# A change to a kernel

A Trainium2 kernel in Tile. Each change is traced through the code before it is run; then its result is given, and at the end why.

## The inputs

From the reference program:

~~~python
D_MODEL = 1024
BATCH = 1
SEQ = 256
DEPTH = 2
MEM_LEN = 256
RNN_WIDTH = D_MODEL
RNN_BLOCKS = 4
RNN_BLOCK = RNN_WIDTH // RNN_BLOCKS
CONV_WIDTH = 4
LRU_C = 8.0
HEAD_DIM = 64
N_Q_HEADS = D_MODEL // HEAD_DIM
N_KV_HEADS = 2
GROUP = N_Q_HEADS // N_KV_HEADS
ATTN_WIDTH = N_Q_HEADS * HEAD_DIM
KV_WIDTH = N_KV_HEADS * HEAD_DIM
WINDOW = 128
BLOCK = 128
ROPE_THETA = 500000.0
ROT_DIM = HEAD_DIM // 4
IN_COLS = 2 * RNN_WIDTH + ATTN_WIDTH + 2 * KV_WIDTH + 2 * D_MODEL
CROSS_HEADS = 4
CROSS_HEAD_DIM = D_MODEL // CROSS_HEADS
CROSS_WIDTH = CROSS_HEADS * CROSS_HEAD_DIM
D_FF = -(-8 * D_MODEL // (3 * 256)) * 256
LN_EPS = 1e-5
DEEPNORM_ALPHA = (2 * DEPTH) ** 0.25
DEEPNORM_BETA = (8 * DEPTH) ** -0.25
NEG_INF = -1e30
D_ATTN = 512
ATTN_HEADS = 4
ATTN_QK_DIM = 64
ATTN_V_DIM = 128
Q_BLOCK = 128
REL_BUCKETS = 32
REL_MAX_DISTANCE = 128
SUBLN_EPS = 1e-5
D_HYENA = 512
HYENA_ORDER = 2
HYENA_SHORT_CONV = 3
N_DIRS = 2
FILTER_BANDS = 16
FILTER_WIDTH = 64
def setup_inputs(seed=0):
    out = dict(first_inputs(seed))
    for name, value in second_inputs(seed + 1).items():
        if name != "x":
            out[name + "_2"] = value
    return out
def setup_inputs(seed=0):
    import zlib
    import numpy as np
    out = dict(_drawn_inputs(seed))
    spreads = {}
    factors = {'conv_b': 2.744,
     'b_rg': 64.0,
     'b_ig': 57.977,
     'sinks': 8.0,
     'conv_b_2': 8.0,
     'flt_b1_2': 6.696,
     'flt_b2_2': 6.033,
     'flt_b3_2': 4.144,
     'flt_freq_2': 8.0}
    for name, (base, spread) in spreads.items():
        noise = np.random.default_rng([zlib.crc32(name.encode()), seed]).standard_normal(out[name].shape)
        drawn = base * np.exp(spread * noise) if base else spread * noise
        out[name] = __import__('jax').numpy.asarray(drawn.astype(out[name].dtype))
    for name, factor in factors.items():
        out[name] = (out[name] * factor).astype(out[name].dtype)
    return out
~~~

## The kernel

This version passes the check below. Parts that the changes do not touch are left out, as marked.

~~~python
import math
from types import SimpleNamespace
from contextlib import ExitStack
import numpy as np
import concourse.bass as bass
import concourse.tile as tile
from concourse import mybir
from concourse.masks import make_identity
from concourse._compat import with_exitstack
F32 = mybir.dt.float32
F32R = mybir.dt.float32r
AF = mybir.ActivationFunctionType
ALU = mybir.AluOpType
AX = mybir.AxisListType.X
PSUM = bass.MemoryType.PSUM
P = 128
D = 1024
KD = D // P
S = 256
TB = S // P
DEPTH = 2
D_FF = 2816
ALPHA = (2 * DEPTH) ** 0.25
LN_EPS = 1e-5
NEG = -1e30
MAGIC = 12582912.0
TWO_PI_A = 6.28125
TWO_PI_B = float(np.float32(0.0019350051879882812))
TWO_PI_C = 2.0 * math.pi - TWO_PI_A - TWO_PI_B
PI_LIM = 3.1415925
MAN = dict(engines={mybir.EngineType.PE, mybir.EngineType.SP})
NW = 3
NSLOT = 33
NTMP = 6
NKEEP = 5
L_LN = 2700.0
L_TX = 0.0
# ... lines 38 to 72 left out
class Chunk:
    def __init__(self, srcs, a, b, by_col, fns, hold=False):
        self.srcs, self.a, self.b, self.by_col, self.fns, self.hold = srcs, a, b, by_col, fns, hold
        self.raw = None
class Co:
    def __init__(self, gen, ready):
        self.gen, self.ready, self.done, self.done_t = gen, ready, False, 0.0
class Net:
    def __init__(self, ctx, tc, a):
        self.tc, self.nc, self.a = tc, tc.nc, a
        self.const = ctx.enter_context(tc.tile_pool(name="const", bufs=1))
        self.wraw = ctx.enter_context(tc.tile_pool(name="wraw", bufs=2))
        self.wspl = ctx.enter_context(tc.tile_pool(name="wspl", bufs=NW))
        self.slots = ctx.enter_context(tc.tile_pool(name="slots", bufs=NSLOT))
        self.sm = ctx.enter_context(tc.tile_pool(name="sm", bufs=2))
        self.ps = ctx.enter_context(tc.tile_pool(name="ps", bufs=4, space=PSUM))
        self.pa = ctx.enter_context(tc.tile_pool(name="pa", bufs=4, space=PSUM))
        self.dr = ctx.enter_context(tc.tile_pool(name="dr", bufs=1, space=bass.MemoryType.DRAM))
        self.n = 0
        self.t = 0.0
        self.chains, self.bg = [], []
        nc = self.nc
        self.ident = self.const.tile([P, P], F32, name="ident")
        make_identity(nc, self.ident)
        self.mhalf = self.const.tile([P, 4], F32, name="mhalf")
        nc.vector.memset(self.mhalf, -0.5)
    def spawn(self, gen, bg=False):
        co = Co(gen, self.t)
        (self.bg if bg else self.chains).append(co)
        return co
    def advance(self, co, pool):
        try:
            lat = next(co.gen)
            co.ready = self.t + (lat or 0.0)
        except StopIteration as e:
            co.done, co.done_t = True, self.t + (e.value or 0.0)
            pool.remove(co)
    def pump(self):
        while True:
            due = [c for c in self.chains if c.ready <= self.t]
            if not due:
                return
            self.advance(due[0], self.chains)
    def idle(self, until=None):
        for c in self.bg:
            if c.ready <= self.t:
                self.advance(c, self.bg)
                return
        nxt = [c.ready for c in self.chains + self.bg if c.ready > self.t]
        if until is not None:
            nxt.append(until)
        self.t = max(self.t, min(nxt))
    def wait(self, co):
        while not co.done:
            if any(c.ready <= self.t for c in self.chains):
                self.pump()
            elif co in self.bg and co.ready <= self.t:
                self.advance(co, self.bg)
            else:
                self.idle()
        while self.t < co.done_t:
            if any(c.ready <= self.t for c in self.chains):
                self.pump()
            else:
                self.idle(co.done_t)
    def run_stream(self, gen):
        items, halves = [], []
        state = {"end": False}
        def pull():
            while not state["end"]:
                try:
                    it = next(gen)
                except StopIteration:
                    state["end"] = True
                    return
                items.append(it)
                if isinstance(it, Chunk):
                    halves.extend([(it, 0), (it, 1)])
                    return
        dma_next, split_next = 0, 0
        chunks = []
        def dma_one():
            nonlocal dma_next
            while len(halves) // 2 <= dma_next and not state["end"]:
                pull()
            if dma_next >= len(halves) // 2:
                return
            c = halves[2 * dma_next][0]
            c.raw = self.wraw.tile([P, c.a, c.b], F32, tag="raw", name=self.nm("raw"))
            for sel, s in c.srcs:
                self.nc.sync.dma_start(c.raw if sel is None else c.raw[:, sel, :], s)
            dma_next += 1
        def split_one():
# ... lines 166 to 175 left out
            hi = self.wspl.tile([P] + shape, F32R, tag="wh", name=self.nm("wh"))
            lo = self.wspl.tile([P] + shape, F32R, tag="wl", name=self.nm("wl"))
# ... lines 178 to 207 left out
    def nm(self, s):
        self.n += 1
        return f"{s}_{self.n}"
    def slot(self, name, shape, dt=F32):
        return self.slots.tile([P] + list(shape), dt, tag="slot", name=self.nm(name))
    def hl(self, name, shape):
        return self.slot(name + "h", shape, F32R), self.slot(name + "l", shape, F32R)
    def fmt(self, name, n=2, dt=F32):
        return [self.slot(name, [4, S], dt) for _ in range(n)]
    def fmhl(self, name, n=2):
        return self.fmt(name + "h", n, F32R), self.fmt(name + "l", n, F32R)
    @staticmethod
    def pr(t, j):
        return t[j // 2][:, (j % 2) * 2:(j % 2) * 2 + 2, :]
    @staticmethod
    def ch(t, k):
        return t[k // 4][:, k % 4, :]
    def ch2(self, t, k, s=slice(None)):
        return self.ch(t[0], k)[:, s], self.ch(t[1], k)[:, s]
    def pr2(self, t, j):
        return self.pr(t[0], j), self.pr(t[1], j)
    def pst(self, shape, name="ps"):
        t = self.ps.tile([P, 512], F32, tag="ps", name=self.nm(name))
        return self.view(t, shape)
    def pch(self, shape, name="pc"):
        t = self.pa.tile([P, 512], F32, tag="pa", name=self.nm(name))
        return self.view(t, shape)
    def tmp(self, shape, name="s", dt=F32):
        t = self.sm.tile([P, 520], dt, tag="tmp", name=self.nm(name), bufs=NTMP)
        return self.view(t, shape)
    def keep(self, shape, name="s", dt=F32):
        t = self.sm.tile([P, 512], dt, tag="keep", name=self.nm(name), bufs=NKEEP)
        return self.view(t, shape)
    def tiny(self, n, name="t"):
        t = self.sm.tile([P, 16], F32, tag="tiny", name=self.nm(name), bufs=16)
        return t[:, :n]
    @staticmethod
    def view(t, shape):
        n = 1
        for s in shape:
            n *= s
        ap = t[:, :n]
        if len(shape) == 1:
            return ap
        if len(shape) == 2:
            return ap.rearrange("p (a b) -> p a b", a=shape[0])
        return ap.rearrange("p (a b c) -> p a b c", a=shape[0], b=shape[1])
    def split(self, hi, lo, src):
        self.nc.scalar.activation(hi, src, AF.Copy)
        self.nc.vector.tensor_tensor(lo, src, hi.bitcast(F32), op=ALU.subtract)
    def mm(self, out, l, r, start, stop):
        n = 1
        for d in out.shape[1:]:
            n *= d
        if l.dtype == F32R:
            self.t += n / 2.4 * (1 if n >= 256 else 4)
        else:
            self.t += n / 2.4 * (2 if l.shape[0] <= 64 else 4)
        self.nc.tensor.matmul(out, lhsT=l, rhs=r, start=start, stop=stop)
    def mm3(self, out, l, r, first, last):
        lh, ll = l
        rh, rl = r
        self.mm(out, lh, rh, first, False)
        self.mm(out, lh, rl, False, False)
        self.mm(out, ll, rh, False, last)
    def tr(self, out, in_):
        k = in_.shape[0]
        self.t += 107
        self.nc.tensor.transpose(out, in_, self.ident[:k, :k])
    def fm(self, w, c0, ncols, x, evac, kc=KD):
        step = 2048 // kc
        nm = step // 2 // P
        for c in range(c0, c0 + ncols, step):
            box = {}
            def half(h, wh, wl, c=c, box=box):
                xx = x()
                for i in range(h * nm, h * nm + nm):
                    o = (i - h * nm) * P
                    if i % 2 == 0:
                        box["ps"] = self.pst([2, S], "fm")
                    ps = box["ps"]
                    for k in range(kc):
                        if k == 4:
                            self.pump()
                        self.mm3(ps[:, i % 2, :], (wh[:, k, o:o + P], wl[:, k, o:o + P]),
                                 self.ch2(xx, k), k == 0, k == kc - 1)
                    if i % 2 == 1:
                        evac(((c - c0) + (i // 2) * 256) // 256, ps)
            yield Chunk([(None, w[:, c:c + step].rearrange("(k p) f -> p k f", p=P))], kc, step,
                        True, [lambda wh, wl, f=half: f(0, wh, wl),
                               lambda wh, wl, f=half: f(1, wh, wl)])
    def tm(self, w, c0, ncols, x, evac):
        for c in range(c0, c0 + ncols, 256):
# ... lines 301 to 303 left out
            def part(h, tb, wt, ps):
                xx = x()
                t = slice(tb * P, tb * P + P)
                for k in range(4):
                    g = h * 4 + k
                    self.mm3(ps, self.ch2(xx, g, t), (wt[0][:, k, :], wt[1][:, k, :]),
                             g == 0, g == KD - 1)
            def first(wh, wl, box=box, last=last, part=part):
                box["ps"] = [self.pch([256], "tm") for _ in range(TB)]
                box["w"] = wh, wl
                part(0, 0, (wh, wl), box["ps"][0])
                if not last:
                    self.pump()
                    part(0, 1, (wh, wl), box["ps"][1])
            def second(wh, wl, box=box, last=last, part=part, ci=ci):
                part(1, 0, (wh, wl), box["ps"][0])
                evac(ci, 0, box["ps"][0])
                self.pump()
                if last:
                    part(0, 1, box["w"], box["ps"][1])
                part(1, 1, (wh, wl), box["ps"][1])
                evac(ci, 1, box["ps"][1])
            yield Chunk([(None, w[:, c:c + 256].rearrange("(k p) f -> p k f", p=P))], KD, 256,
                        False, [first, second], hold=last)
    def rstd(self, out, ss, scale, eps):
        if scale == 1.0:
            self.nc.vector.tensor_scalar(out, ss, eps, None, op0=ALU.add)
        else:
            self.nc.vector.tensor_scalar(out, ss, scale, eps, op0=ALU.mult, op1=ALU.add)
        n = out.shape[-1]
        self.nc.gpsimd.tensor_tensor(out, out, self.mhalf[:, :n], op=ALU.pow)
# ... lines 335 to 357 left out
    def load_x(self, src, name):
        ts = []
        for tb in range(TB):
            t = self.slot(name, [D])
            self.nc.sync.dma_start(t, src[tb * P:(tb + 1) * P, :])
            ts.append(t)
        return ts
    VEC1 = ["conv_w", "conv_b", "b_rg", "b_ig", "lru_lambda", "ln1_g", "ln1_b", "ln2_g", "ln2_b",
            "ln3_g", "ln3_b"]
    def load_common(self):
# ... lines 368 to 380 left out
        self.rope = self.const.tile([P, TB, 16], F32, name="rope")
        nc.gpsimd.dma_start(self.rope, a["c_rope"].rearrange("(b p) f -> p b f", p=P))
        self.mask = self.const.tile([P, S], F32, name="mask")
        nc.gpsimd.dma_start(self.mask, a["c_mask"])
        self.sink = self.const.tile([P, DEPTH * 16], F32, name="sink")
        nc.gpsimd.dma_start(self.sink, a["sinks"].rearrange("l h -> (l h)")[None, :]
                            .to_broadcast([P, DEPTH * 16]))
    def load_vecs(self):
        nc = self.nc
        self.v1, self.rates = [], []
        for l in range(DEPTH):
            ps = self.pch([self.nrows1], "vt")
            self.tr(ps, self.rows1[:self.nrows1, l, :])
            v = self.const.tile([P, self.nrows1], F32, name=f"v1_{l}")
            nc.vector.tensor_copy(v, ps)
            self.v1.append(v)
            self.rates.append(self.decay_rates(l))
    def vec1(self, l, nme):
        o, n = self.off1[nme]
        return self.v1[l][:, o:o + n]
    def decay_rates(self, l):
        nc = self.nc
        lam = self.vec1(l, "lru_lambda")
        st = self.const.tile([P, 4, 8], F32, name=f"rates_{l}")
# ... lines 405 to 414 left out
    def ln_evac(self, t, h, n=256):
        nc = self.nc
        st = {}
        def f(c, tb, ps):
            if c == 0 and tb == 0:
                for b in range(TB):
                    st[b] = self.sm.tile([P, D // n, 6], F32, tag="bst", name=self.nm("bst"))
# ... lines 422 to 435 left out
        return f
    def ln_co(self, l, i, t, hT, last=False):
        nc, a = self.nc, self.a
        gb = [self.slot("gb", [D]) for _ in range(2)]
        for j, s in enumerate((f"ln{i}_g", f"ln{i}_b")):
            nc.gpsimd.dma_start(gb[j], a[s][l:l + 1, :].to_broadcast([P, D]))
        if not last:
            yield L_LN
            yield from self.to_fm(t, hT, (self.vec1(l, f"ln{i}_g"), self.vec1(l, f"ln{i}_b")))
        eng = nc.vector if last else nc.gpsimd
        for tb in range(TB):
            eng.tensor_tensor(t[tb], t[tb], gb[0], op=ALU.mult)
            eng.tensor_tensor(t[tb], t[tb], gb[1], op=ALU.add)
# ... lines 449 to 472 left out
        ps = self.pch([2, S], "kt")
# ... lines 474 to 488 left out
        while not all(c.done for c in cos):
            yield 2000
        return 1500
    def swa_run(self, l, s, kv):
# ... lines 493 to 495 left out
        for tb in (1, 0):
# ... lines 497 to 500 left out
            for r0 in range(0, 4, nh):
# ... lines 502 to 508 left out
                for e in range(2):
# ... lines 510 to 514 left out
                    tt = self.sm.tile([P, 4, 4], F32, tag="sst", name=self.nm("sst"), bufs=6)
# ... lines 516 to 552 left out
    def conv4(self, l, s):
# ... lines 554 to 567 left out
        def ev(j, ps):
            xp = self.sm.tile([P, 2, S + 4], F32, tag="xp", name=self.nm("xp"), bufs=2)
            nc.gpsimd.memset(xp[:, :, 0:3], 0.0)
            nc.scalar.activation(xp[:, :, 3:S + 3], ps, AF.Copy)
            s.conv = self.spawn(co(j, xp))
# ... lines 573 to 632 left out
    def act_proj(self, w, c0, x, func, s, name):
        def ev(j, ps):
            if j == 0:
                setattr(s, name, self.fmt(name))
            self.nc.scalar.activation(self.pr(getattr(s, name), j), ps, func)
        return self.fm(w, c0, 1024, x, ev)
    def merge(self, wa, wb, xa, xb, s, kc):
        nc = self.nc
        def ev1(j, ps):
            x = self.pr(s.sa, j)
            nc.vector.tensor_tensor(x, x, ps, op=ALU.mult)
        yield from self.fm(wa, 0, 1024, xa, ev1, kc=kc)
        def ev2(j, ps):
            if j == 0:
                s.mg = self.fmhl("mg")
            x = self.pr(s.sb, j)
            nc.vector.tensor_tensor(x, x, ps, op=ALU.mult)
            nc.vector.tensor_tensor(x, x, self.pr(s.sa, j), op=ALU.add)
            self.split(*self.pr2(s.mg, j), x)
        yield from self.fm(wb, 0, 1024, xb, ev2, kc=kc)
    def mixer(self, l, s):
# ... lines 654 to 656 left out
        def evq(c, tb, ps):
            if c == 0 and tb == 0:
                s.q = [self.slot("q", [D]) for _ in range(TB)]
                kvt = self.slot("kv", [2, TB, 256])
                s.kv, s.kT = kvt[:, 0], kvt[:, 1]
            dst = s.kv[:, tb, :] if c == 4 else s.q[tb][:, c * 256:c * 256 + 256]
            nc.scalar.activation(dst, ps, AF.Copy)
        yield from self.tm(w, 2048, 1280, x, evq)
        def start():
            if l == 0:
                self.load_vecs()
            s.xc = self.fmt("xc")
            s.swa = self.spawn(self.swa_co(l, s))
# ... lines 670 to 672 left out
        def pre():
            self.wait(s.conv)
            s.r, s.ig = self.fmt("r"), self.fmt("ig")
        yield pre
        yield from self.gates(l, s)
        def post():
            s.rnn = self.spawn(self.rnn_co(l, s))
        yield post
        yield from self.act_proj(w, 4352, x, AF.Sigmoid, s, "sa")
        yield from self.act_proj(w, 3328, x, AF.Sigmoid, s, "sb")
        yield lambda: self.wait(s.swa)
        def xb():
            return s.yr
        m = self.merge(a["w_br_attn"][l], a["w_br_rnn"][l], lambda: s.ya, xb, s, KD)
        n = 0
        for it in m:
            if n == 4:
                yield lambda: self.wait(s.rnn)
            n += 1
            yield it
        yield from self.out_proj(a["w_out"][l], lambda: s.mg, s)
    def out_proj(self, w, x, s):
        def begin():
            s.t = [self.slot("t", [D]) for _ in range(TB)]
        yield begin
        yield from self.tm(w, 0, 1024, x, self.ln_evac(lambda: s.t, lambda: s.h))
    def ln_start(self, l, i, s, last=False):
        def f():
            s.hT = None if last else self.fmhl(f"h{i}")
            s.ln = self.spawn(self.ln_co(l, i, s.t, s.hT, last))
            s.h = s.t
        return f
    def cross_k(self, l, s):
        def ev(j, ps):
            if j == 0:
                s.K = self.fmhl("ck")
            self.split(*self.pr2(s.K, j), ps)
        return self.fm(self.a["ckv_w"][l], 0, 1024, lambda: self.memT, ev)
    def cross_v(self, l, s):
        def ev(c, tb, ps):
            if c == 0 and tb == 0:
                s.V = [self.hl("cv", [D]) for _ in range(TB)]
            sl = slice(c * 256, c * 256 + 256)
            self.split(s.V[tb][0][:, sl], s.V[tb][1][:, sl], ps)
        return self.tm(self.a["ckv_w"][l], 1024, 1024, lambda: self.memT, ev)
    def cross_co(self, s, hp):
        nc = self.nc
        q, K = s.cq, s.K
        pt = self.hl("cp", [4, S])
        st = []
        yield 1500 * hp
        for tb in range(TB):
            t = slice(tb * P, (tb + 1) * P)
            ps = self.pch([2, S], "cs")
            for j in range(2):
                for d in range(2):
                    c = (hp * 2 + j) * 2 + d
                    self.mm3(ps[:, j, :], self.ch2(q, c, t), self.ch2(K, c), d == 0, d == 1)
            tt = self.sm.tile([P, 2, 2], F32, tag="cst2", name=self.nm("cst2"), bufs=4)
            m, dn = tt[:, 0, :], tt[:, 1, :]
            nc.vector.reduce_max(m, ps, axis=AX)
            nc.vector.tensor_scalar(m, m, -0.0625, None, op0=ALU.mult)
            sc = self.keep([2, S], "cse")
            for j in range(2):
                nc.scalar.activation(sc[:, j, :], ps[:, j, :], AF.Exp, bias=m[:, j:j + 1],
                                     scale=0.0625, accum_out=dn[:, j:j + 1])
            st.append((sc, dn))
            yield 1000
        yield 1000
        for sc, dn in st:
            nc.vector.reciprocal(dn, dn)
            for j in range(2):
                nc.vector.tensor_scalar(sc[:, j, :], sc[:, j, :], dn[:, j:j + 1], None,
                                        op0=ALU.mult)
        yield 2000
        for tb in range(TB):
            sc = st[tb][0]
            pp = self.pch([4, P], "cpt")
            for j in range(2):
                for kb in range(TB):
                    self.tr(pp[:, j * 2 + kb, :], sc[:, j, kb * P:(kb + 1) * P])
            t = slice(tb * P, (tb + 1) * P)
            self.split(pt[0][:, :, t], pt[1][:, :, t], pp)
            yield 800
        s.pts[hp] = pt
        return 1500
    def cross_out(self, s):
        s.o = self.fmhl("co")
        for hd in range(4):
            pt = s.pts[hd // 2]
            ps = self.pch([2, S], "cov")
            for d in range(2):
                c = hd * 2 + d
                cs = slice(c * P, (c + 1) * P)
                for kb in range(TB):
                    i = (hd % 2) * 2 + kb
                    self.mm3(ps[:, d, :], (s.V[kb][0][:, cs], s.V[kb][1][:, cs]),
                             (pt[0][:, i, :], pt[1][:, i, :]), kb == 0, kb == 1)
            self.split(*self.pr2(s.o, hd), ps)
            self.pump()
    def ffn(self, l, s):
        nc, a = self.nc, self.a
        wi, wo = a["ffn_wi"][l], a["ffn_wo"][l]
        n = D_FF // 256
        xs = {}
        pss = {}
        def begin():
            s.acc = [[self.pch([512], "ff") for _ in range(2)] for _ in range(TB)]
            s.t = [self.slot("t", [D]) for _ in range(TB)]
            s.fx = s.hT
        def act(j):
            g = self.tmp([2, S], "silu")
            nc.scalar.activation(g, pss[j, 0], AF.Silu)
            nc.vector.tensor_tensor(g, g, pss[j, 1], op=ALU.mult)
            xs[j] = self.keep([2, S], "ah", F32R), self.keep([2, S], "al", F32R)
            self.split(*xs[j], g)
        def up(j):
            for i, c in enumerate((j * 256, D_FF + j * 256)):
                def ev(_, ps, i=i):
                    pss[j, i] = ps
                    if i == 1:
                        act(j)
                yield from self.fm(wi, c, 256, lambda: s.fx, ev)
        ev_ln = self.ln_evac(lambda: s.t, lambda: s.h, 512)
        def down(j):
            box = {}
            last = j == n - 1
            def part(k, tb, w):
                t = slice(tb * P, (tb + 1) * P)
                x = xs[j]
                for c in range(2):
                    sl = slice(c * 512, c * 512 + 512)
                    self.mm3(s.acc[tb][c], (x[0][:, k, t], x[1][:, k, t]),
                             (w[0][:, 0, sl], w[1][:, 0, sl]),
                             j == 0 and k == 0, j == n - 1 and k == 1)
            def first(wh, wl):
                box["w"] = wh, wl
                part(0, 0, (wh, wl))
                if not last:
                    part(0, 1, (wh, wl))
            def second(wh, wl):
                part(1, 0, (wh, wl))
                if last:
                    for c in range(2):
                        ev_ln(c, 0, s.acc[0][c])
                    part(0, 1, box["w"])
                part(1, 1, (wh, wl))
                if last:
                    for c in range(2):
                        ev_ln(c, 1, s.acc[1][c])
            yield Chunk([(None, wo[j * 256:(j + 1) * 256, :].rearrange("(k p) f -> p k f", p=P))],
                        2, D, False, [first, second], hold=last)
        yield begin
        for j in range(n):
            yield from up(j)
            if j:
                yield from down(j - 1)
        yield from down(n - 1)
    def mem_co(self, mem):
        yield 3000
        yield from self.to_fm(mem, self.memT)
    def block1(self, s):
        nc, a = self.nc, self.a
        def begin():
            self.load_common()
            s.h = self.load_x(a["x"][0], "x")
            s.hT = self.fmhl("xT")
            for _ in self.to_fm(s.h, s.hT):
                pass
            mem = self.load_x(a["mem"][0], "mem")
            self.memT = self.fmhl("memT")
            s.mem = self.spawn(self.mem_co(mem))
            if self.both:
                self.load_block2()
        begin()
        nxt = SimpleNamespace()
        for l in range(DEPTH):
            last = l == DEPTH - 1
            yield from self.mixer(l, s)
            yield self.ln_start(l, 1, s)
# ... lines 853 to 860 left out
            def kin(nxt=nxt):
                s.K = nxt.K
                self.wait(s.ln)
            yield kin
            def evq(j, ps):
                if j == 0:
                    s.cq = self.fmhl("cq")
                self.split(*self.pr2(s.cq, j), ps)
            yield from self.fm(a["cq_w"][l], 0, 1024, lambda: s.hT, evq)
            def soft():
                s.pts = {}
                s.cos = [self.spawn(self.cross_co(s, hp)) for hp in range(2)]
            yield soft
            if last and self.both:
                def fil():
                    self.begin_filters()
                    self.start_filter(0)
                yield fil
            elif self.both:
                yield self.block2_vecs
            yield from v1
            def outc(nxt=nxt):
                s.V = nxt.V
                for c in s.cos:
                    self.wait(c)
                self.cross_out(s)
            yield outc
            yield from self.out_proj(a["co_w"][l], lambda: s.o, s)
            yield self.ln_start(l, 2, s)
            kg = []
            if not last:
                nxt = SimpleNamespace()
                kg = list(self.cross_k(l + 1, nxt))
                yield from kg[:2]
            yield lambda: self.wait(s.ln)
            yield from self.ffn(l, s)
            yield self.ln_start(l, 3, s, last)
            if not last:
                yield from kg[2:]
            yield lambda: self.wait(s.ln)
    def load_block2(self):
        nc, a = self.nc, self.a
        mlp = self.slot("mlp", [1024])
        rows = self.slot("rows", [DEPTH, P])
        for o, cnt, s in (
                (0, 8, a["pre_norm_2"].rearrange("l (c p) -> c l p", p=P)),
                (8, 36, a["conv_w_2"].rearrange("l k (c p) -> (k c) l p", p=P)),
                (44, 12, a["conv_b_2"].rearrange("l (c p) -> c l p", p=P))):
            nc.gpsimd.dma_start(rows[o:o + cnt, :, :], s)
        fr = mlp[:4, 768:768 + DEPTH * 64].rearrange("p (l d) -> p l d", d=64)
        for j, s in enumerate(("flt_b1_2", "flt_b2_2", "flt_b3_2", "flt_freq_2")):
            nc.gpsimd.dma_start(fr[j:j + 1, :, :], a[s][None, :, :])
        self.nt = self.const.tile([P, TB + 1], F32, name="nt")
        nc.gpsimd.dma_start(self.nt, a["c_nt"])
        self.zT = mlp[:33, 0:S]
        nc.gpsimd.dma_start(self.zT, a["c_z"])
        self.fw = mlp[:64, S:S + DEPTH * 3 * 64].rearrange("p (a b) -> p a b", b=64)
        for l in range(DEPTH):
            for j, s in enumerate(("flt_w1_2", "flt_w2_2", "flt_w3_2")):
                kk = 33 if j == 0 else 64
                nc.gpsimd.dma_start(self.fw[:kk, l * 3 + j, :], a[s][l])
        self.rows2 = rows, fr
    def block2_vecs(self):
# ... lines 924 to 926 left out
        for l in range(DEPTH):
            ps = self.pch([56], "vt")
            self.tr(ps, rows[0:56, l, :])
            v = self.const.tile([P, 56], F32, name=f"v2_{l}")
            nc.vector.tensor_copy(v, ps)
            self.v2.append(v)
            ps = self.pch([4], "ft")
            self.tr(ps[:64, :], fr[:, l, :])
            f = self.const.tile([64, 4], F32, name=f"fv_{l}")
            nc.vector.tensor_copy(f, ps[:64, :])
            self.fv.append(f)
        self.a3 = [None] * DEPTH
        self.mlp = [self.spawn(self.mlp_co(l)) for l in range(DEPTH)]
    def load_dft(self):
        nc, a = self.nc, self.a
        raw = self.slot("dft", [TB, 512])
        nc.gpsimd.dma_start(raw, a["c_fwd"].rearrange("(b p) f -> p b f", p=P))
        self.fwd = self.hl("fwd", [TB, 512])
        self.split(*self.fwd, raw)
        raw = self.tmp([2, S], "dfti")
        nc.gpsimd.dma_start(raw, a["c_inv"].rearrange("(b p) f -> p b f", p=P))
        inv = self.slot("inv", [2, 2, S], F32R)
        self.invb = inv[:, 0], inv[:, 1]
        self.split(*self.invb, raw)
    def inv(self, fc, t=slice(None)):
        if fc < 2:
            return self.fwd[0][:, fc, 0:S][:, t], self.fwd[1][:, fc, 0:S][:, t]
        return self.invb[0][:, fc - 2, t], self.invb[1][:, fc - 2, t]
    def load_bias(self):
        nc, a = self.nc, self.a
        oh = self.tmp([512], "oh")[:32, :]
        nc.gpsimd.dma_start(oh, a["c_bucket"])
        rb = self.tiny(4, "rb")[:32]
        nc.gpsimd.dma_start(rb, a["rel_bias_2"])
        rbx = self.tmp([4, P], "rbx")[:32]
        nc.vector.tensor_copy(rbx, rb[:, :, None].to_broadcast([32, 4, P]))
        flat = self.dr.tile([4, (P + 1) * 512], F32, name="scr")
        for hp in range(2):
            vec = self.slot("vec", [2, 512])
            for j in range(2):
                ps = self.pch([512], "vec")
                nc.tensor.matmul(ps, lhsT=rbx[:, hp * 2 + j, :], rhs=oh, start=True, stop=True)
                nc.vector.tensor_copy(vec[:, j, :], ps)
            nc.gpsimd.dma_start(
                flat[hp * 2:hp * 2 + 2, :P * 512].rearrange("h (p r) -> p h r", r=512), vec)
        self.bias = []
        for hp in range(2):
            b = self.slot("bias", [2, 384])
            src = flat[hp * 2:hp * 2 + 2, 127:127 + P * 511].rearrange("h (p r) -> p h r", r=511)
            nc.gpsimd.dma_start(b, src[:, :, 0:384])
            self.bias.append(b)
    def mlp_co(self, l):
        nc, a = self.nc, self.a
        fv = self.fv[l]
        yield 2000 * l
        x = self.zT
        for j in range(3):
            kk = 33 if j == 0 else 64
            ps = self.pch([S], "fl")[:64, :]
            nc.tensor.matmul(ps, lhsT=self.fw[:kk, l * 3 + j, :], rhs=x, start=True, stop=True)
            g = self.tmp([2, S], "fa")[:64]
            arg, n = g[:, 0, :], g[:, 1, :]
            ts, stt = nc.vector.tensor_scalar, nc.vector.scalar_tensor_tensor
# ... lines 990 to 995 left out
            if j == 2:
                x = self.const.tile([64, S], F32, name=f"a3_{l}")
# ... lines 998 to 1002 left out
    def filter_piece(self, l, o, R0, res):
        nc, a = self.nc, self.a
        hf = [self.slot("hfb", [TB, 512]) for _ in range(2)]
        for d in range(2):
            c = (d * 2 + o) * 512
            wo = self.tmp([512], "fwo")[:64, :]
            nc.gpsimd.dma_start(wo, a["flt_w_out_2"][l][:, c:c + 512])
            dl = self.tmp([512], "fdl")
            nc.gpsimd.dma_start(dl, a["flt_deltas_2"][l:l + 1, c:c + 512].to_broadcast([P, 512]))
            nc.scalar.activation(dl, dl, AF.Abs)
            for tb in range(TB):
                nc.scalar.activation(hf[d][:, tb, :], dl, AF.Exp, scale=self.nt[:, tb:tb + 1])
                ps = self.pch([512], "fh")
                self.mm(ps, self.a3[l][:, tb * P:(tb + 1) * P], wo, True, True)
                nc.vector.tensor_tensor(hf[d][:, tb, :], ps, hf[d][:, tb, :], op=ALU.mult)
            yield 1500
        f, b = hf
        nc.vector.memset(b[0:1, 0, :], 0.0)
        fb = self.tmp([512], "fb")[0:1, :]
        nc.gpsimd.dma_start(fb, a["flt_bias_2"][l, o:o + 1, :])
        nc.vector.tensor_tensor(f[0:1, 0, :], f[0:1, 0, :], fb, op=ALU.add)
        E = self.hl("fe", [TB, 512])
        O = self.hl("fo", [TB, 512])
        for tb in range(TB):
            tmp = self.tmp([512], "ft")
            nc.vector.tensor_tensor(tmp, f[:, tb, :], b[:, tb, :], op=ALU.add)
            self.split(E[0][:, tb, :], E[1][:, tb, :], tmp)
            nc.vector.tensor_tensor(f[:, tb, :], f[:, tb, :], b[:, tb, :], op=ALU.subtract)
            self.split(O[0][:, tb, :], O[1][:, tb, :], f[:, tb, :])
        yield 5000
        Pt, Qt = self.slot("P", [2, 512]), self.slot("Q", [2, 512])
        R = R0[:, o, :]
        def dft(fc, src):
            ps = self.pch([512], "fd")
            cs = slice(fc * P, (fc + 1) * P)
            for tb in range(TB):
                self.mm3(ps, (self.fwd[0][:, tb, cs], self.fwd[1][:, tb, cs]),
                         (src[0][:, tb, :], src[1][:, tb, :]), tb == 0, tb == 1)
            return ps
        for fc in range(2):
            s = self.nt[:, 2:3] if fc == 0 else 1.0 / 256.0
            nc.scalar.activation(Pt[:, fc, :], dft(fc, E), AF.Copy, scale=s)
            yield 0
            nc.scalar.activation(Qt[:, fc, :], dft(2 + fc, O), AF.Copy, scale=s)
            yield 0
        nc.vector.memset(Qt[0:1, 0, :], 0.0)
        nc.vector.tensor_copy(R, Pt[:, 0, :])
        nc.scalar.activation(R[0:1, :], dft(2, E)[0:1, :], AF.Copy, scale=1.0 / 512.0)
        res[o] = Pt, Qt, R
    def spectrum(self, u, flt, box):
        nc = self.nc
        Pt, Qt, R0 = flt
        YA, YB = self.hl("YA", [2, 512]), self.hl("YB", [2, 512])
        tt = nc.vector.tensor_tensor
        for fc in range(2):
            pss = []
            for part in (fc, 2 + fc):
                ps = self.pch([512], "dft")
                cs = slice(part * P, (part + 1) * P)
                for tb in range(TB):
                    self.mm3(ps, (self.fwd[0][:, tb, cs], self.fwd[1][:, tb, cs]),
                             (u[0][:, tb, :], u[1][:, tb, :]), tb == 0, tb == 1)
                pss.append(ps)
            A, B = pss
            t = [self.tmp([512], "cx") for _ in range(4)]
            R = R0 if fc == 0 else Pt[:, 1, :]
            tt(t[0], A, Pt[:, fc, :], op=ALU.mult)
# ... lines 1070 to 1077 left out
        def get(fc, s=slice(None)):
            y = YA if fc < 2 else YB
            return y[0][:, fc % 2, s], y[1][:, fc % 2, s]
        box.Y = get
        yield 4000
    def diff_setup(self, l, za):
        nc, a = self.nc, self.a
        li = 0.8 - 0.6 * math.exp(-0.3 * l)
        lv = self.tmp([4, 64], "lamv")
        for j, s in enumerate(("lam_q1_2", "lam_k1_2", "lam_q2_2", "lam_k2_2")):
            nc.gpsimd.dma_start(lv[:, j, :], a[s][l:l + 1, :].to_broadcast([P, 64]))
        lm = self.sm.tile([P, 4], F32, tag="lam", name=self.nm("lam"), bufs=1)
        for j in range(2):
# ... lines 1091 to 1103 left out
    def diff_co(self, s, tb):
# ... lines 1105 to 1110 left out
        for hp in range(2):
# ... lines 1112 to 1116 left out
            st = self.sm.tile([P, 2, 2, 2], F32, tag="cst", name=self.nm("cst"), bufs=4)
# ... lines 1118 to 1160 left out
        ss = self.tiny(4, "oss")
        jk = self.tmp([4, 128], "jk")
        for h in range(4):
            nc.scalar.activation(jk[:, h, :], po[:, h, :], AF.Square, accum_out=ss[:, h:h + 1])
# ... lines 1165 to 1171 left out
        yield 4500
        pt = self.pch([4, P], "yt")
        for h in range(4):
            self.tr(pt[:, h, :], y[:, h, :])
        self.split(s.ya[0][0][:, :, t], s.ya[1][0][:, :, t], pt)
        return 1500
    def conv3(self, l, s):
        nc = self.nc
        def co(j, up):
            v2 = self.v2[l]
            yield 800
            for i in range(2):
                c = j * 2 + i
                d = self.ch(s.uc, c)
                nc.vector.tensor_scalar(d, up[:, i, 0:S], v2[:, 8 + c:9 + c],
                                        v2[:, 44 + c:45 + c], op0=ALU.mult, op1=ALU.add)
                for k in range(1, 3):
                    nc.vector.scalar_tensor_tensor(
                        d, up[:, i, k:k + S], v2[:, 8 + k * 12 + c:9 + k * 12 + c], d,
                        op0=ALU.mult, op1=ALU.add)
                yield 1000
        def ev(j, ps):
            if j % 2 == 0:
                if j == 0:
                    s.uc = []
                s.uc.append(self.slot("uc", [4, S]))
            up = self.sm.tile([P, 2, S + 4], F32, tag="xp", name=self.nm("up"), bufs=2)
            nc.gpsimd.memset(up[:, :, 0:1], 0.0)
            nc.gpsimd.memset(up[:, :, S + 1:S + 2], 0.0)
            nc.scalar.activation(up[:, :, 1:S + 1], ps, AF.Copy)
            s.conv = self.spawn(co(j, up))
            if j == 3:
                s.hy = self.spawn(self.hyena_co(s, s.conv))
        return ev
    def hyena_co(self, s, conv):
        nc = self.nc
        while not conv.done:
            yield 1300
        yield 2000
        def to_tm(src, tb):
            ps = self.pch([512], "ut")
            for c in range(4):
                self.tr(ps[:, c * P:(c + 1) * P], src[:, c, tb * P:(tb + 1) * P])
            return ps
        hv = self.hl("hv", [TB, 512])
        for tb in range(TB):
            self.split(hv[0][:, tb, :], hv[1][:, tb, :], to_tm(s.uc[0], tb))
        yield 500
        x1 = self.slot("x1", [TB, 512])
        for tb in range(TB):
            nc.scalar.activation(x1[:, tb, :], to_tm(s.uc[1], tb), AF.Copy)
        yield 1000
        box = SimpleNamespace()
        yield from self.spectrum(hv, s.flt[0], box)
        z = self.hl("z", [TB, 512])
        for tb in range(TB):
            ps = self.pch([512], "c1")
            for fc in range(4):
                self.mm3(ps, self.inv(fc, slice(tb * P, (tb + 1) * P)), box.Y(fc), fc == 0, fc == 3)
            zt = self.tmp([512], "zt")
            nc.vector.tensor_tensor(zt, ps, x1[:, tb, :], op=ALU.mult)
            self.split(z[0][:, tb, :], z[1][:, tb, :], zt)
        yield 2500
        yield from self.spectrum(z, s.flt[1], box)
        while not s.gate_done:
            yield 2000
        s.yh = [self.slot("yhh", [4, S], F32R)], [self.slot("yhl", [4, S], F32R)]
        x2 = s.uc[2]
        for cp in range(2):
            ps = self.pch([2, S], "c2")
            for j in range(2):
                cs = slice((cp * 2 + j) * P, (cp * 2 + j + 1) * P)
# ... lines 1244 to 1250 left out
    def pre_co(self, l, s):
        nc = self.nc
        xn = [self.slot("xn", [D]) for _ in range(TB)]
        s.hT = self.fmhl("n2")
        for tb in range(TB):
            ss = self.tiny(1, "ss")
            nc.scalar.activation(xn[tb], s.x[tb], AF.Square, accum_out=ss)
            rs = self.tiny(1, "rs")
            self.rstd(rs, ss, 1.0 / D, 1e-6)
            nc.vector.tensor_scalar(xn[tb], s.x[tb], rs, None, op0=ALU.mult)
        yield 4000
        yield from self.to_fm(xn, s.hT, (self.v2[l][:, 0:8], None))
    def layer2(self, l, s, out):
        nc, a = self.nc, self.a
        w = a["w_in_2"][l]
        x = lambda: s.hT
        def start():
            s.gate_done = False
            s.flt = self.flt[l]
            self.wait(self.spawn(self.pre_co(l, s)))
        yield start
        yield from self.fm(w, 2048, 1536, x, self.conv3(l, s))
        def evqk(j, ps):
            if j == 0:
                s.qk = self.fmt("qk")
            nc.scalar.activation(self.pr(s.qk, j), ps, AF.Copy)
        yield from self.fm(w, 0, 1024, x, evqk)
        def evv(c, tb, ps):
            if c == 0 and tb == 0:
                s.v, s.za = self.slot("v", [TB, 512]), self.slot("za", [TB, 512])
            sl = slice((c % 2) * 256, (c % 2) * 256 + 256)
            if c < 2:
                nc.scalar.activation(s.v[:, tb, sl], ps, AF.Copy)
            else:
                nc.scalar.activation(s.za[:, tb, sl], ps, AF.Silu)
        yield from self.tm(w, 1024, 1024, x, evv)
        def attn():
            s.lm = self.diff_setup(l, s.za)
            s.ya = [self.slot("ya2h", [4, S], F32R)], [self.slot("ya2l", [4, S], F32R)]
            s.at = [self.spawn(self.diff_co(s, tb)) for tb in range(TB)]
        yield attn
        def evz(j, ps):
            zz = self.tmp([2, S], "zz")
            sl = slice(j * 2, j * 2 + 2)
            nc.scalar.activation(zz, ps, AF.Silu)
            nc.vector.tensor_tensor(s.uc[2][:, sl, :], s.uc[2][:, sl, :], zz, op=ALU.mult)
            s.gate_done = j == 1
        yield from self.fm(w, 3584, 512, x, evz)
        yield from self.act_proj(w, 4096, x, AF.Sigmoid, s, "sa")
        yield from self.act_proj(w, 5120, x, AF.Sigmoid, s, "sb")
        def wait_at():
            for c in s.at:
                self.wait(c)
        yield wait_at
        m = self.merge(a["w_pa_2"][l], a["w_ph_2"][l], lambda: s.ya, lambda: s.yh, s, 4)
        n = 0
        for it in m:
            if n == 2:
                yield lambda: self.wait(s.hy)
            n += 1
            yield it
        def begin():
            s.pn = self.slot("pn", [D])
            nc.gpsimd.dma_start(s.pn, a["post_norm_2"][l:l + 1, :].to_broadcast([P, D]))
            s.ss = [self.sm.tile([P, 4], F32, tag="pss", name=self.nm("pss")) for _ in range(TB)]
            s.xo = [self.slot("xo", [D]) for _ in range(TB)]
        yield begin
        def evo(c, tb, ps):
            sl = slice(c * 256, c * 256 + 256)
            xo = s.xo[tb]
            jk = self.tmp([256], "jk2")
            nc.scalar.activation(jk, ps, AF.Square, accum_out=s.ss[tb][:, c:c + 1])
            nc.vector.tensor_tensor(xo[:, sl], ps, s.pn[:, sl], op=ALU.mult)
            if c == 3:
# ... lines 1325 to 1327 left out
                for c2 in range(2):
                    s2 = slice(c2 * 512, c2 * 512 + 512)
                    nc.vector.scalar_tensor_tensor(xo[:, s2], xo[:, s2], sm, s.x[tb][:, s2],
                                                   op0=ALU.mult, op1=ALU.add)
                    if out is not None:
                        nc.sync.dma_start(out[tb * P:(tb + 1) * P, s2], xo[:, s2])
                if tb == 1:
                    s.x = s.xo
        yield from self.tm(a["w_out_2"][l], 0, 1024, lambda: s.mg, evo)
    def begin_filters(self):
        self.load_dft()
        self.flt = [{}, {}]
        self.fco = []
        for l in range(DEPTH):
            self.fco.append([])
    def start_filter(self, l):
        R0 = self.slot("R", [2, 512])
        for o in range(2):
            self.fco[l].append(self.spawn(self.filter_piece(l, o, R0, self.flt[l]), bg=True))
    def finish_filter(self, l):
        for c in self.fco[l]:
            self.wait(c)
    def block2(self, s, out):
        def begin():
            if not self.both:
                self.load_block2()
                self.block2_vecs()
                for c in self.mlp:
                    self.wait(c)
                self.begin_filters()
                self.start_filter(0)
            self.load_bias()
            s.x = s.h
        yield begin
        for l in range(DEPTH):
            def fin(l=l):
                self.finish_filter(l)
                if l == 0:
                    self.start_filter(1)
            yield fin
            yield from self.layer2(l, s, out if l == DEPTH - 1 else None)
    def build(self, what, out):
        self.both = what == 3
        s = SimpleNamespace()
        def stream():
            if what & 1:
                yield from self.block1(s)
            else:
                s.h = self.load_x(self.a["x"][0], "x")
            if what & 2:
                yield from self.block2(s, out)
            else:
                def fin():
                    for tb in range(TB):
                        self.nc.sync.dma_start(out[tb * P:(tb + 1) * P, :], s.h[tb])
                yield fin
        with self.tc.manual_schedule(**MAN):
            self.run_stream(stream())
@with_exitstack
def net_kernel(ctx: ExitStack, tc: tile.TileContext, a: dict, out: bass.AP):
    Net(ctx, tc, a).build(3, out[0])
_OUT = (1, 256, 1024)
def kernel(**inputs):
    import concourse.bacc as _bacc
    import concourse.tile as _tile
    from concourse.bass_utils import run_bass_kernel_spmd as _run
    nc = _bacc.Bacc("TRN2", target_bir_lowering=False, num_devices=1)
    arrays, args = {}, {}
    for name, v in list(inputs.items()) + list(shape_constants().items()):
        v = np.ascontiguousarray(v)
        arrays[f"in_{name}_dram"] = v
        args[name] = nc.dram_tensor(f"in_{name}_dram", v.shape, mybir.dt.from_np(v.dtype),
                                    kind="ExternalInput").ap()
    out = nc.dram_tensor("out_0_dram", _OUT, F32, kind="ExternalOutput").ap()
# ... lines 1402 to 1406 left out
~~~

## The check

Each version is built for the chip and then run in the instruction-level simulator with its race detector on. The run must end, and the outputs must be finite and agree with the reference within bounds. A version can fail by a data race, a semaphore race, a deadlock, NaN or inf, wrong values, a read of memory that it has not written, or a refusal by the build. The simulator fills memory that was never written with NaN and refuses most reads of bytes that still belong to an earlier tile. Tile gives a tile its slot at its first write; tiles of one tag take their slots in the order in which the code first writes them, while other ready work may be reordered; a deadlock over slots is found when the kernel is built. The race detector takes semaphore waits and drains, with what follows from them, as order. Queue order serves between TensorE's matmuls and transposes, except in the row-tile case below; on another engine it does not order a compute instruction's write after an earlier compute instruction's read, whatever the distance. It also counts as data races, when nothing orders them, two engines on one PSUM bank and 32-partition quadrant, reads included; two matmuls from different row tiles of one tiling mode into one bank and quadrant; and two Pool instructions in which different Q7 cores both read or both write the same 16 partitions, the cores being counted from each operand's start partition. A wait on an engine's compute instruction covers its earlier compute instructions. Most reads of SBUF or PSUM bytes last written under another tensor's name are refused, padding included.

## Change 1, to the kernel above

~~~diff
--- before.py
+++ after.py
@@ -871,12 +871,7 @@
                 s.pts = {}
                 s.cos = [self.spawn(self.cross_co(s, hp)) for hp in range(2)]
             yield soft
-            if last and self.both:
-                def fil():
-                    self.begin_filters()
-                    self.start_filter(0)
-                yield fil
-            elif self.both:
+            if not last and self.both:
                 yield self.block2_vecs
             yield from v1
             def outc(nxt=nxt):
@@ -884,6 +879,9 @@
                 for c in s.cos:
                     self.wait(c)
                 self.cross_out(s)
+                if last and self.both:
+                    self.begin_filters()
+                    self.start_filter(0, 0)
             yield outc
             yield from self.out_proj(a["co_w"][l], lambda: s.o, s)
             yield self.ln_start(l, 2, s)
@@ -893,6 +891,8 @@
                 kg = list(self.cross_k(l + 1, nxt))
                 yield from kg[:2]
             yield lambda: self.wait(s.ln)
+            if last and self.both:
+                yield lambda: self.spawn(self.prep_co())
             yield from self.ffn(l, s)
             yield self.ln_start(l, 3, s, last)
             if not last:
@@ -958,17 +958,14 @@
         nc.gpsimd.dma_start(oh, a["c_bucket"])
         rb = self.tiny(4, "rb")[:32]
         nc.gpsimd.dma_start(rb, a["rel_bias_2"])
-        rbx = self.tmp([4, P], "rbx")[:32]
-        nc.vector.tensor_copy(rbx, rb[:, :, None].to_broadcast([32, 4, P]))
+        yield 4000
+        ps = self.pst([512], "vec")[:4, :]
+        self.mm(ps, rb, oh, True, True)
+        vec = self.tmp([512], "vec")[:4, :]
+        nc.vector.tensor_copy(vec, ps)
         flat = self.dr.tile([4, (P + 1) * 512], F32, name="scr")
-        for hp in range(2):
-            vec = self.slot("vec", [2, 512])
-            for j in range(2):
-                ps = self.pch([512], "vec")
-                nc.tensor.matmul(ps, lhsT=rbx[:, hp * 2 + j, :], rhs=oh, start=True, stop=True)
-                nc.vector.tensor_copy(vec[:, j, :], ps)
-            nc.gpsimd.dma_start(
-                flat[hp * 2:hp * 2 + 2, :P * 512].rearrange("h (p r) -> p h r", r=512), vec)
+        nc.gpsimd.dma_start(flat[:, :P * 512].rearrange("h (p r) -> h p r", r=512),
+                            vec[:, None, :].to_broadcast([4, P, 512]))
         self.bias = []
         for hp in range(2):
             b = self.slot("bias", [2, 384])
@@ -1012,11 +1009,12 @@
             nc.scalar.activation(dl, dl, AF.Abs)
             for tb in range(TB):
                 nc.scalar.activation(hf[d][:, tb, :], dl, AF.Exp, scale=self.nt[:, tb:tb + 1])
-                ps = self.pch([512], "fh")
+                ps = self.pst([512], "fh")
                 self.mm(ps, self.a3[l][:, tb * P:(tb + 1) * P], wo, True, True)
                 nc.vector.tensor_tensor(hf[d][:, tb, :], ps, hf[d][:, tb, :], op=ALU.mult)
             yield 1500
         f, b = hf
+        yield 1500
         nc.vector.memset(b[0:1, 0, :], 0.0)
         fb = self.tmp([512], "fb")[0:1, :]
         nc.gpsimd.dma_start(fb, a["flt_bias_2"][l, o:o + 1, :])
@@ -1029,7 +1027,10 @@
             self.split(E[0][:, tb, :], E[1][:, tb, :], tmp)
             nc.vector.tensor_tensor(f[:, tb, :], f[:, tb, :], b[:, tb, :], op=ALU.subtract)
             self.split(O[0][:, tb, :], O[1][:, tb, :], f[:, tb, :])
-        yield 5000
+        self.fdft[l].append(self.spawn(self.filter_dft(o, E, O, R0, res), bg=True))
+    def filter_dft(self, o, E, O, R0, res):
+        nc = self.nc
+        yield 6000
         Pt, Qt = self.slot("P", [2, 512]), self.slot("Q", [2, 512])
         R = R0[:, o, :]
         def dft(fc, src):
@@ -1217,6 +1218,8 @@
         for tb in range(TB):
             self.split(hv[0][:, tb, :], hv[1][:, tb, :], to_tm(s.uc[0], tb))
         yield 500
+        while not s.flt_done:
+            yield 1000
         x1 = self.slot("x1", [TB, 512])
         for tb in range(TB):
             nc.scalar.activation(x1[:, tb, :], to_tm(s.uc[1], tb), AF.Copy)
@@ -1265,11 +1268,15 @@
         w = a["w_in_2"][l]
         x = lambda: s.hT
         def start():
-            s.gate_done = False
+            s.gate_done = s.flt_done = False
             s.flt = self.flt[l]
             self.wait(self.spawn(self.pre_co(l, s)))
         yield start
         yield from self.fm(w, 2048, 1536, x, self.conv3(l, s))
+        def flt():
+            self.finish_filter(l)
+            s.flt_done = True
+        yield flt
         def evqk(j, ps):
             if j == 0:
                 s.qk = self.fmt("qk")
@@ -1337,16 +1344,23 @@
     def begin_filters(self):
         self.load_dft()
         self.flt = [{}, {}]
-        self.fco = []
-        for l in range(DEPTH):
-            self.fco.append([])
-    def start_filter(self, l):
-        R0 = self.slot("R", [2, 512])
-        for o in range(2):
-            self.fco[l].append(self.spawn(self.filter_piece(l, o, R0, self.flt[l]), bg=True))
+        self.fco = [[], []]
+        self.fdft = [[], []]
+        self.fR = [None, None]
+    def start_filter(self, l, o):
+        if o == 0:
+            self.fR[l] = self.slot("R", [2, 512])
+        self.fco[l].append(self.spawn(self.filter_piece(l, o, self.fR[l], self.flt[l])))
     def finish_filter(self, l):
         for c in self.fco[l]:
             self.wait(c)
+        for c in self.fdft[l]:
+            self.wait(c)
+    def prep_co(self):
+        yield from self.load_bias()
+        for l, o in ((0, 1), (1, 0), (1, 1)):
+            self.start_filter(l, o)
+            yield 20000
     def block2(self, s, out):
         def begin():
             if not self.both:
@@ -1355,16 +1369,11 @@
                 for c in self.mlp:
                     self.wait(c)
                 self.begin_filters()
-                self.start_filter(0)
-            self.load_bias()
+                self.start_filter(0, 0)
+                self.spawn(self.prep_co())
             s.x = s.h
         yield begin
         for l in range(DEPTH):
-            def fin(l=l):
-                self.finish_filter(l)
-                if l == 0:
-                    self.start_filter(1)
-            yield fin
             yield from self.layer2(l, s, out if l == DEPTH - 1 else None)
     def build(self, what, out):
         self.both = what == 3
~~~

### Trace

1. The diff, hunk by hunk.
 - `soft`: `fil` goes; `block2_vecs` stays for layer 0.
 - `outc`: gains `begin_filters` and `start_filter(0, 0)` for the last layer.
 - Before the last `ffn`: spawns `prep_co`.
 - `load_bias`: becomes a generator. One matmul of M=4, K=32, N=512 into a `ps` bank, one copy to a `tmp` tile, one broadcast DMA to `flat`.
 - `filter_piece`: `pch` becomes `pst`, one extra `yield 1500`, and the DFT tail moves to `filter_dft`, spawned in `bg`.
 - `hyena_co`: waits on `s.flt_done`.
 - `layer2`: sets the flag, with `finish_filter(l)` after the `conv3` stream.
 - `begin_filters`, `start_filter`, `finish_filter`, `block2`: lists `fco`, `fdft`, `fR`; pieces are now chains, not `bg`.

2. Late binding in `outc`. `last` is a closure variable, and `run_stream` pulls the generator ahead. Could layer 0's `outc` see `last` True? After `outc` come four `out_proj` chunks, two `cross_k` chunks from `kg[:2]` and the whole `ffn` before the loop variable moves. The raw pool has `bufs=2` and the split pool `NW = 3`, so prefetch cannot get that far. `last` is right.

3. `self.a3[0]` and `self.nt` at `start_filter(0, 0)`. `block2_vecs` spawns `mlp_co` in layer 0, and `nt` is loaded in `load_block2`. A whole layer-0 FFN of about 11 × 15,000 time units lies between, so `mlp_co` has run. Both are written under their own names.

4. The bias values. Before: `rbx[b, h, p] = rb[b, h]`, so each partition p held `sum_b rb[b,h]*oh[b,r]`, stored at `flat[h, p*512+r]`. Now `self.mm(ps, rb, oh, True, True)` has lhsT [32, 4] and rhs [32, 512], giving `ps[h, r]`, the same sum. The DMA writes `flat[:, :P * 512]` as [4, 128, 512] from `vec[:, None, :].to_broadcast([4, P, 512])`. The source repeats; each destination element is named once. The Trainium skill on DMA permits a repeating source and forbids only a repeating destination. The partition remains dim 0 of `vec`.

5. Reading back. `127:127 + P*511` ends at 65,535, inside the 65,536 elements written per head. `flat` is a Tile DRAM tile, so the read depends on the write. Values and coverage agree with the former ones.

6. Legality. Output [4, 512] fp32 fills one 2 KiB bank on partitions 0–3; both operands start at partition 0. VectorE evacuates it to SBUF, and the DMA leaves from SBUF. This matmul with `start` True clears only the `has_written` bits of the bank, in quadrant 0 only, and only a finished tile held that bank earlier. Nothing here is refused.

7. PSUM banks during the FFN. `s.acc` takes all four `pa` banks from the first `down` to the end. Does any pumped chain ask for `pch` then? `load_bias` and `filter_piece` use `pst`. `filter_dft` uses `pch` but is `bg`, advanced only by `idle` or `wait`; `ffn` calls only `pump`, which walks `self.chains`. So no `pa` demand arises there.

8. `ps` banks during the FFN. `pss[j, 0]` lives until `act(j)`, and `pss[j, 1]` joins it. A piece takes two banks per step, each read by VectorE at once. Suppose `pss[j,0]` in bank 0, d=0 uses banks 1 and 2, d=1 uses 3 and then needs another. With a rotating ring it would need bank 0, whose release is later on TensorE: a cycle. But slots come from a free pool; the `slot` tag already shows it, since `memT` outlives far more than 33 later allocations. Bank 1 is free after its `tensor_tensor`, so there is no cycle.

9. `tmp` tiles, six. `oh` lives across `yield 4000`, under one `up` step pair (about 10,000). A piece holds `wo`, `dl`, then `fb` and `ft`; `silu` one. The total stays at or below six.

10. Progress of coroutines. `hyena_co` waits for `s.flt_done`, set after `finish_filter(l)`, which waits only on pieces and DFTs. Pieces wait on nothing of hyena. `prep_co` takes about 4,000 + 3 × 20,000, against an FFN of roughly 169,000, so `fco[0]` has both entries and `fdft` is filled before the wait. `fdft[l]` is looped only after every `fco[l]` is done. No host-side loop hangs.

11. Slots in the last FFN, 33 in all. `h` 2, `hT` 4, `t` 2, `fwd` 2, `inv` 1, `bias` 2; four pieces' E and O, undrained since `bg` does not run: 16; `hfb` of the running piece 2. Sum 31. `R` takes a slot only at its first write in `filter_dft`. It fits.

12. Slots at layer2 l=0. `pre_co`'s `yield 4000` should let `dft(0,0)` run (about 1,280 per step). At `finish_filter(0)`: x 2, `hT` 4, `bias` 2, `fwd`/`inv` 3, `flt[0][0]` with R 3, three E/O sets 12, `uc` 2 after `hv` frees the first, `hv` 2: 30. P and Q make 32, then E/O of (0,1) drop to 28.

13. Next: `x1` +1, `uc[1]` −1, `qk` +2, `YA`/`YB` +4 gives 34. Does the 34th deadlock? `hv` is released by the fc=1 matmuls of the same `spectrum` call. Those need only two more `pa` banks, of four, and no later slot, so the wait ends.

14. Attention: x 2, `hT` 4, `uc` 1, `bias` 2, `fwd`/`inv` 3, layer-1 E/O 8, Y 4, `qk` 2, `v`, `za`, `ya` 2 make 30, plus whatever `diff_co` takes in left-out lines. `evz` soon sets `gate_done`, which frees Y and `uc[2]`. The printed lines show no cycle.

15. Data order of the split filter. `Pt`, `Qt`, `R` are written in `filter_dft` and `res[o]` set at its end; `spectrum` reads `s.flt[0]` after `flt_done`. E and O pass as arguments and stay alive as tiles. `R[:, o, :]` halves are disjoint between o=0 and o=1. Every read follows its writer in emission, so Tile adds the waits.

16. Weighing. Values of bias and filters are unchanged and PSUM pools are kept apart. The riskiest new load is the layer-1 E/O tiles waiting in `bg` through layer2 l=0, a possible slot deadlock; steps 12 and 13 close what is printed through the early release of `hv`. The forecast is a pass, with deadlock the chief alternative.

Verdict before the run: it passes the check (chance of passing: 66 in 100).

### Result

The version passed the check.

## Why change 1 passed

A near version deadlocked:

~~~text
DeadlockException: Deadlock detected!
Tile up_1712_12539 (needed by I-12540, InstMemset from kernel.py::1200) is waiting for a slot of tag 'xp' of pool 'sm' (bufs=2); all of that tag's slots are held by up_1697_12400, up_1704_12469.
Tile fh_1445_10663 (needed by I-10664, InstMatmult from kernel.py::266) is waiting for a slot of tag 'pa' of pool 'pa' (bufs=4); all of that tag's slots are held by ff_1376_10300, ff_1377_10301, ff_1378_10302, ff_1379_10303.
Tile wh_1448_10695 (needed by I-10697, InstActivation from kernel.py::256) is waiting for a slot of tag 'wh' of pool 'wspl' (bufs=3); all of that tag's slots are held by wh_1433_10616, wh_1435_10632, wh_1438_10650.
[cut]
~~~

From that version to this one:

~~~diff
--- before.py
+++ after.py
@@ -960,5 +960,5 @@
         nc.gpsimd.dma_start(rb, a["rel_bias_2"])
         yield 4000
-        ps = self.pch([512], "vec")[:4, :]
+        ps = self.pst([512], "vec")[:4, :]
         self.mm(ps, rb, oh, True, True)
         vec = self.tmp([512], "vec")[:4, :]
@@ -1010,5 +1010,5 @@
             for tb in range(TB):
                 nc.scalar.activation(hf[d][:, tb, :], dl, AF.Exp, scale=self.nt[:, tb:tb + 1])
-                ps = self.pch([512], "fh")
+                ps = self.pst([512], "fh")
                 self.mm(ps, self.a3[l][:, tb * P:(tb + 1) * P], wo, True, True)
                 nc.vector.tensor_tensor(hf[d][:, tb, :], ps, hf[d][:, tb, :], op=ALU.mult)
~~~

The easiest place to break was a filter piece pumped inside the last `ffn`. There `s.acc = [[self.pch([512], "ff") ...` takes four `pa` banks, and `bufs=4` leaves none. They are first written in `down(0)` and freed only after the last `down` and its `ev_ln`. `half` calls `self.pump()` at `k == 4`, so pieces started by `prep_co`, which are chains, put matmuls between the FFN's own.

The line that keeps this right is `ps = self.pst([512], "fh")`: the piece draws on pool `ps`, where VectorE empties the piece's own banks without later matmuls.

The near version had `self.pch([512], "fh")`. Its message shows the effect: `fh_1445_10663`, needed by I-10664, waits for a `pa` slot, and all four are held by the `ff` tiles 1376 to 1379. PE stands in `MAN`, so its matmuls keep written order; those that would finish `ff` likely stand behind I-10664. The waiting `wh` and `xp` tiles are likely consequences. The deciding rule, that a tile takes its slot at its first write, comes from the check's text; the holders come from the message.

`filter_dft` still uses `pch`, but it is spawned with `bg=True`, and `pump` walks only `self.chains`.

On a chip. No chip run of this version is shown, and a pass in the simulator leaves that open.

The trace in hindsight. Step 7 decided it: four `pa` banks held through the FFN, pieces on `pst`, the DFT tail kept in `bg`. Step 8 adds that a piece's own `ps` banks come free without later matmuls. Recounted: step 11 gives 31, step 12 gives 30, 32 and 28, step 13 gives 34, step 14 gives 30. Step 16 named the layer-1 E/O slots as the riskiest load, while the near run broke at the `pa` banks that step 7 had closed. Steps 7 and 10 to 14 lean on `run_stream`, `spectrum` or `diff_co`, partly left out, so their slot counts are estimates. The pass settles the open doubt over a `slot` deadlock in steps 13 and 14 for this build.

To carry over. When work is moved so that it is pumped inside a loop whose accumulators hold every bank of a PSUM pool, check which pool each matmul of the moved work draws on. With PE in `MAN`, so that its matmuls keep written order, a tile of the full pool waits for a release that stands behind it on TensorE.
